# Transformer block: gated delta-rule attention, convolution branch, Strassen-Winograd feed-forward

A Trainium2 kernel in Tile, and a series of changes to it. Each change is traced through the code, then its result is given.

The kernel projects the normalised input tile by tile: `unit` loads a weight on the SyncE queue, and ScalarE and VectorE split it into `whi` and `wlo` for the three products of `split3` on TensorE. A stepped `queue` of heads, `glu` and `gate` generators interleaves these projections with the chunked recurrence of each head and the 31-tap convolution. While units run, `feed_one` prepares weight sums in DRAM: a SyncE copy into a slice of `sums`, then an accumulating DMA on the GpSimd queue. `pair` uses these sums for gate and up products with `f` of `F0` and above. The down projection uses seven products over `set1` to `set4`, with weight sums that `dsums` stores in `wsum`; dependency tracking, pool slots and `issue_after` edges order all of it.

## The inputs

The reference program's inputs, by name, type and shape:

~~~text
x: float32 [1, 512, 1024]
norm1_w: float32 [1, 1024]
w_in: float32 [1, 1024, 8208]
b_glu: float32 [1, 2048]
b_gates: float32 [1, 2048]
dn_conv_w: float32 [1, 4, 3072]
dn_A_log: float32 [1, 8]
dn_dt_bias: float32 [1, 8]
dn_norm_w: float32 [1, 128]
dn_w_o: float32 [1, 1024, 1024]
cm_dw_w: float32 [1, 31, 1024]
cm_dw_b: float32 [1, 1024]
cm_ln_w: float32 [1, 1024]
cm_ln_b: float32 [1, 1024]
cm_w_pw2: float32 [1, 1024, 1024]
cm_b_pw2: float32 [1, 1024]
w_out: float32 [1, 1024, 1024]
norm2_w: float32 [1, 1024]
ffn_w_gate_up: float32 [1, 1024, 5632]
ffn_w_down: float32 [1, 2816, 1024]
norm_f_w: float32 [1024]
~~~

## The kernel

This version passes the check below. Parts that the changes do not touch are left out, as marked.

~~~python
from contextlib import ExitStack, contextmanager, nullcontext
import concourse.bass as bass
from concourse import mybir
from concourse._compat import with_exitstack
F32 = mybir.dt.float32
F32R = mybir.dt.float32r
I32 = mybir.dt.int32
AF = mybir.ActivationFunctionType
ALU = mybir.AluOpType
PSUM = bass.MemoryType.PSUM
DRAM = bass.MemoryType.DRAM
P = 128
T = 512
NT = 4
D = 1024
KD = 8
H = 8
FF = 22
OFF = 1600
PAD = 416
PAD3 = 368
START = 84
ROUND = 40
EPS = 1e-6
@with_exitstack
def block_kernel(ctx, tc, a):
    nc = tc.nc
    V, S, G, PE = nc.vector, nc.scalar, nc.gpsimd, nc.tensor
    small = ctx.enter_context(tc.tile_pool(name="small", bufs=1))
    wp = ctx.enter_context(tc.tile_pool(name="wp", bufs=3))
    pas = ctx.enter_context(ExitStack())
    pa_ = pas.enter_context(tc.tile_pool(name="pA", bufs=1))
    keep = ctx.enter_context(ExitStack())
    kp = keep.enter_context(tc.tile_pool(name="keep", bufs=1))
    base = ctx.enter_context(tc.tile_pool(name="base", bufs=1, side="right"))
    hps = ctx.enter_context(ExitStack())
    hp = hps.enter_context(tc.tile_pool(name="hp", bufs=1, side="right"))
    dram = ctx.enter_context(tc.tile_pool(name="scr", bufs=2, space=DRAM))
    base.tile([P, PAD3], F32, name="pad")
    cst = base.tile([P, 7 * P + 18], F32, name="cst")
# ... lines 41 to 43 left out
    vec = small.tile([P, 90], F32, name="vec")
# ... lines 45 to 47 left out
    rowp = small.tile([P, 2, H], F32, name="rowp")
    c4w = small.tile([P, 24, 4], F32, name="c4w")
    c31w = small.tile([P, KD, 31], F32, name="c31w")
    half = small.tile([P, 1], F32, name="half")
    V.memset(half, -0.5)
    half4 = small.tile([P, NT], F32, name="half4")
    V.memset(half4, -0.5)
    root4 = base.tile([P, NT], F32, name="root4")
    V.memset(root4, 0.5)
    one = small.tile([P, 1], F32, name="one")
    V.memset(one, 1.0)
    epsc = base.tile([P, 1], F32, name="epsc")
    V.memset(epsc, EPS)
    hh = hp.tile([P, KD, T], F32R, name="hh")
    hl = hp.tile([P, KD, T], F32R, name="hl")
    hhk, hlk = ([t[:, k, :] for k in range(KD)] for t in (hh, hl))
    mark = {}
    def marked(b, kind="drain"):
        mark[b.ins.engine, kind] = b.ins
        return b
    @contextmanager
    def behind(only=None):
        with ExitStack() as st:
            for i in list(mark.values()):
                if only is None or i.engine == only:
                    st.enter_context(tc.issue_after(i))
            yield
    loads, start_feed = [], [False]
    last = [None]
    def unit(ap, pool=None):
        aps = ap if isinstance(ap, tuple) else (ap,)
        n = T * len(aps) if isinstance(ap, tuple) else 1024
        raw, hi, lo = ((pool or wp).tile([P, n if pool else 1024], t, name=x)[:, 0:n]
                       for t, x in ((F32, "raw"), (F32R, "whi"), (F32R, "wlo")))
        for i, p in enumerate(aps):
            loads.append(nc.sync.dma_start(raw[:, i * T:(i + 1) * T] if len(aps) > 1 else raw, p))
        if start_feed[0] and feed:
            feed_one(last[0])
        marked(S.activation(hi, raw, AF.Copy), "unit")
        marked(V.tensor_tensor(out=lo, in0=raw, in1=hi.bitcast(F32), op=ALU.subtract), "unit")
        return hi, lo
    def split3(ps, wt, xh, xl, first, last, mv=False):
        wh, wl = wt
        terms = ((wh, xh), (wh, xl), (wl, xh))
        for i, (w, m) in enumerate(terms):
            l, r = (m, w) if mv else (w, m)
            marked(PE.matmul(ps, l, r, start=first and i == 0, stop=last and i == 2))
    def col_tile(ps, ap, xh, xl):
        hi, lo = unit(ap)
        for k in range(KD):
            s = slice(k * P, (k + 1) * P)
            split3(ps, (hi[:, s], lo[:, s]), xh[k], xl[k], k == 0, k == KD - 1)
    psm = ctx.enter_context(tc.tile_pool(name="psm", bufs=3, space=PSUM))
    wbt, bat, swt, mrt = (kp.tile([P, T], F32, name="cv", bufs=KD) for _ in range(4))
    wbs = kp.tile([P, T], F32R, name="cv", bufs=KD)
    cv = [kp.tile([P, T], F32, name="cv", bufs=KD) for _ in range(KD)]
    tp = keep.enter_context(tc.tile_pool(name="tp", bufs=2))
    ph1 = ctx.enter_context(ExitStack())
    psg = ph1.enter_context(tc.tile_pool(name="psg", bufs=2, space=PSUM))
    psb = ph1.enter_context(tc.tile_pool(name="psb", bufs=1, space=PSUM))
    pst = ph1.enter_context(tc.tile_pool(name="pst", bufs=1, space=PSUM))
    psc = ph1.enter_context(tc.tile_pool(name="psc", bufs=1, space=PSUM))
    cs = []
    FK, F0 = FF // 2, 6
    sums = {n: dram.tile([FF - F0, P, T], F32, name=n, bufs=1) for n in ("s1", "s2", "s3", "s4")}
    gu = {n: a["wgu"][r * FF + F0:(r + 1) * FF][:, :, c * T:(c + 1) * T]
          for n, r, c in (("A11", 0, 0), ("A12", 0, 1), ("A21", 1, 0), ("A22", 1, 1))}
    feed = [("s1", 0)] + [w for p in range(FF - F0) for w in (("s3", p), ("s2", p), ("s1", p + 1), ("s4", p))]
    feed = [(*w, *{"s1": ("A21", gu["A22"]), "s3": ("A11", gu["A21"]), "s2": ("A11", sums["s1"]),
                   "s4": ("A12", sums["s2"])}[w[0]]) for w in feed if w[1] < FF - F0]
    fed = []
    def feed_one(behind_):
        n, p, m, other = feed.pop(0)
        with tc.issue_after(loads[-1].ins):
            nc.sync.dma_start(sums[n][p], gu[m][p])
        with tc.issue_after((fed[-1] if fed else behind_).ins):
            fed.append(nc.gpsimd.dma_start(sums[n][p], other[p], accum_op=ALU.add, max_dma_last_dim=2048))
    mrow = dram.tile([H, NT, P], F32, name="mrow", bufs=1)
    with tc.tile_pool(name="st", bufs=2) as st:
        st.tile([P, PAD], F32, name="pad", bufs=1)
        uh = st.tile([P, KD, T], F32R, name="uh", bufs=1)
        ul = st.tile([P, KD, T], F32R, name="ul", bufs=1)
        xt = st.tile([P, KD, T], F32, name="xt", bufs=1)
        wb = wbt[:, 0:P].rearrange("p (k c) -> p k c", k=KD)
        early = [[p.tile([P, 1024], dt, name=n, **kw) for dt, n in ((F32, "raw"), (F32R, "whi"), (F32R, "wlo"))]
                 for p, kw in ((wp, {}), (wp, {}), (st, {}), (st, {}))]
        nc.sync.dma_start(vec, a["vec"])
        nc.scalar.dma_start(ident, a["cst"][:, 0:P])
        def load(u, q):
            s = slice(256 * q, 256 * q + 256)
            nc.sync.dma_start(early[u][0][:, s], a["win"][(40, 32, 41, 33)[u]][:, s])
        for q in range(4):
            nc.sync.dma_start(xt[:, 2 * q, :], a["xt"][2 * q])
            load(0, q)
            nc.sync.dma_start(xt[:, 2 * q + 1, :], a["xt"][2 * q + 1])
            if q == 0:
                nc.sync.dma_start(wb, a["wba"])
            for u in (1, 2):
                load(u, q)
        xtok = pa_.tile([P, NT, D], F32, name="A")
        for n in range(NT):
            nc.sync.dma_start(xtok[:, n, :], a["x"][n])
        nc.sync.dma_start(early[3][0], a["win"][33])
        nc.gpsimd.dma_start(c4w, a["c4w"])
        prio = tc.cur_priority
        tc.cur_priority = prio + 300
        nc.sync.dma_start(cst[:, P:], a["cst"][:, P:])
        nc.sync.dma_start(rowp, a["rowp"])
        nc.sync.dma_start(c31w, a["c31w"])
        tc.cur_priority = prio
        wbhl = wbs[:, 0:2 * P].rearrange("p (k i c) -> p k i c", k=KD, i=2)
        wbh, wbl = wbhl[:, :, 0, :], wbhl[:, :, 1, :]
        V.tensor_copy(out=wbh, in_=wb)
        V.tensor_tensor(out=wbl, in0=wb, in1=wbh.bitcast(F32), op=ALU.subtract)
        bps = psg.tile([P, T], F32, name="g")
        eps_ = [p.tile([P, T], F32, name=n) for p, n in ((psm, "mm"), (psm, "mm"), (psm, "mm"), (psb, "b"))]
# ... lines 164 to 178 left out
        ss = st.tile([P, 2, NT], F32, name="rms_ss", bufs=1)
# ... lines 180 to 183 left out
        ps = psg.tile([P, 4, P], F32, name="g")
        for n in range(NT):
            PE.matmul(ps[:, n, :], ss[:, 1, n:n + 1].broadcast_to([P, P]), ident, start=True, stop=True)
        rsb = st.tile([P, T], F32, name="rsb", bufs=1)
# ... lines 188 to 194 left out
        def glu0(i):
            sg = tp.tile([P, T], F32, name="sg")
            V.tensor_tensor(out=sg, in0=eps_[2 * i], in1=rsb, op=ALU.mult)
            S.activation(sg, sg, AF.Sigmoid, bias=b_glu[:, 8 + i:9 + i])
            c = tp.tile([P, T + 30], F32, name="c", bufs=3)
            V.memset(c[:, 0:30], 0.0)
            V.tensor_tensor(out=c[:, 30:], in0=eps_[2 * i + 1], in1=rsb, op=ALU.mult)
            V.scalar_tensor_tensor(out=c[:, 30:], in0=c[:, 30:], scalar=b_glu[:, i:i + 1], in1=sg,
                                   op0=ALU.add, op1=ALU.mult)
            cs.append(c)
# ... lines 205 to 214 left out
        bap = psg.tile([P, 4, P], F32, name="g")
# ... lines 216 to 221 left out
        sm = base.tile([P, 7, NT, H], F32, name="sm")
# ... lines 223 to 245 left out
    gp = ph1.enter_context(tc.tile_pool(name="gp", bufs=1))
    Y = gp.tile([P, NT, P], F32, name="Y")
    Q1 = gp.tile([P, NT, 64], F32, name="Q1")
    Q2 = gp.tile([P, NT, 64], F32, name="Q2")
    X = gp.tile([P, NT, 64], F32, name="X")
    Xd = gp.tile([P, NT, 64], F32, name="Xd")
    Yd = gp.tile([P, NT, 32], F32, name="Yd")
    Yl = gp.tile([P, NT, 64], F32, name="Yl")
    Ye = gp.tile([P, NT, P], F32, name="Ye")
    for t in (X, Y, Q1, Q2, Xd, Yd, Yl, Ye):
        G.memset(t, 0.0)
    def proj(j):
        ps = psm.tile([P, T], F32, name="mm")
        hi, lo = unit(a["win"][j])
        for k in range(KD):
            s = slice(k * P, (k + 1) * P)
            if k:
                yield
            split3(ps, (hi[:, s], lo[:, s]), hh[:, k, :], hl[:, k, :], k == 0, k == KD - 1)
        return ps
    def conv4(j, name):
        ps = yield from proj(j)
        acc = tp.tile([P, T], F32, name="acc4")
        S.activation(acc, ps, AF.Copy, scale=c4w[:, j, 3:4])
        for k in (2, 1, 0):
            s = 3 - k
            marked(V.scalar_tensor_tensor(out=acc[:, s:], in0=ps[:, :T - s], scalar=c4w[:, j, k:k + 1],
                                          in1=acc[:, s:], op0=ALU.mult, op1=ALU.add))
        o = gp.tile([P, NT, P], F32, name=name, bufs=1 if name == "vT" else 3)
        marked(S.activation(o.rearrange("p n t -> p (n t)"), acc, AF.Silu))
        yield
        return o
    zall = pa_.tile([P, H, T], F32, name="A")
    junk = tp.tile([P, T], F32, name="pa", bufs=1)
    def tok(src, pool, tag):
        ps = pool.tile([P, 4, P], F32, name=tag)
        for n in range(NT):
            PE.transpose(ps[:, n, :], src[:, n, :], ident)
        return ps
    def decay(h):
        DT = gp.tile([P, NT, P], F32, name="DT", bufs=2)
        nc.sync.dma_start(DT.rearrange("p n t -> p (n t)"),
                          mrow[h].rearrange("n t -> (n t)").partition_broadcast(P))
        G.tensor_tensor(out=DT, in0=DT, in1=neg.rearrange("p (a t) -> p a t", a=1).broadcast_to([P, NT, P]),
                        op=ALU.add)
        for n in range(NT):
            S.activation(DT[:, n, :], DT[:, n, :], AF.Exp, bias=nmc[:, n, h:h + 1])
        return DT
    def front(h, kT, DT):
        sq = junk[:, 0:P]
        ss = gp.tile([P, 8, NT], F32, name="ss", bufs=5)
# ... lines 297 to 299 left out
        kd = gp.tile([P, 3, P], F32, name="kd", bufs=3)
# ... lines 301 to 308 left out
        ps = psg.tile([P, 4, P], F32, name="g")
        for n in range(NT):
            PE.matmul(ps[:, n, :], kT[:, n, :], kT[:, n, :], start=True, stop=True)
        Un = gp.tile([P, NT, P], F32, name="Un", bufs=3)
# ... lines 313 to 315 left out
        cp = gp.tile([P, NT, 32], F32, name="cp")
# ... lines 317 to 319 left out
        cc = gp.tile([P, NT, 16], F32, name="cc")
        S.activation(cc, cp[:, :, 0:16], AF.Copy, scale=mh1)
        V.scalar_tensor_tensor(out=cc, in0=cp[:, :, 16:32], scalar=mh2, in1=cc, op0=ALU.mult, op1=ALU.add)
        sc = dram.tile([8, 16, NT, 16], F32, name="sc")
        nc.sync.dma_start(sc.rearrange("b k n c -> (b k) n c"), cc)
        U = gp.tile([P, 16, NT, 16], F32, name="U", bufs=2)
# ... lines 326 to 328 left out
        Ud = gp.tile([P, NT, P], F32, name="Ud", bufs=3)
        G.tensor_tensor(out=Ud, in0=Un, in1=mc.rearrange("p (a t) -> p a t", a=1).broadcast_to([P, NT, P]),
                        op=ALU.mult)
        y = gp.tile([P, NT, 16], F32, name="y", bufs=3)
        S.copy(out=y, in_=idc.rearrange("p (a c) -> p a c", a=1).broadcast_to([P, NT, 16]))
        for k in range(15):
            w = 15 - k
            tm = gp.tile([P, NT, 16], F32, name="ytm")
# ... lines 337 to 340 left out
    def front2(kT, qT, vT, DT, ss):
        nk = ss[:, 5]
        ps = tok(vT, psg, "g")
        Vp = gp.tile([P, NT, P], F32, name="Vp", bufs=3)
        for n in range(NT):
            S.activation(Vp[:, n, :], ps[:, n, :], AF.Copy, scale=nk[:, n:n + 1])
        ps = psg.tile([P, 4, P], F32, name="g")
        for n in range(NT):
            PE.matmul(ps[:, n, :], kT[:, n, :], qT[:, n, :], start=True, stop=True)
        at = gp.tile([P, NT, P], F32, name="at", bufs=3)
        V.tensor_tensor(out=at, in0=ps, in1=DT, op=ALU.mult)
        qq = tp.tile([P, NT, P], F32, name="acc4")
        S.activation(qq, qT, AF.Square)
        ps = psg.tile([P, 4, P], F32, name="g")
# ... lines 355 to 358 left out
    def chain(h, kT, qT, ss, kd, b2, Un, Ud, Vp, at, yq, zs):
        sq = junk[:, 0:P]
        y = gp.tile([P, NT, 32], F32, name="yb")
        xc = gp.tile([P, NT, 32], F32, name="xc")
# ... lines 363 to 370 left out
        ps = psb.tile([P, 4, P], F32, name="b")
        for n in range(NT):
            PE.matmul(ps[:, n, 0:16], Ud[:, n, :], xc[:, n, 0:16], start=True, stop=True)
        Q0 = gp.tile([P, NT, 16], F32, name="Q0")
        S.activation(Q0, ps[:, :, 0:16], AF.Copy)
        yield 2
        ps = psb.tile([P, 4, P], F32, name="b")
# ... lines 378 to 391 left out
        ps = psb.tile([P, 4, P], F32, name="b")
# ... lines 393 to 400 left out
        ps = psb.tile([P, 4, P], F32, name="b")
# ... lines 402 to 411 left out
        ps = psb.tile([P, 4, P], F32, name="b")
# ... lines 413 to 416 left out
        ps = psb.tile([P, 4, P], F32, name="b")
# ... lines 418 to 421 left out
        o = gp.tile([P, NT, P], F32, name="o", bufs=3)
        Sp = None
        for n in range(NT):
            ps = pst.tile([P, 4, P], F32, name="st")
            if n == 0:
                R = Vp[:, 0, :]
            else:
                PE.matmul(ps[:, 0, :], kT[:, n, :], Sp, start=True, stop=True)
                PE.matmul(ps[:, 2, :], qT[:, n, :], Sp, start=True, stop=True)
                R = gp.tile([P, P], F32, name="R", bufs=3)
# ... lines 432 to 435 left out
            w = gp.tile([P, P], F32, name="w", bufs=2)
# ... lines 437 to 441 left out
            if n < NT - 1:
                Sn = gp.tile([P, P], F32, name="S", bufs=2)
# ... lines 444 to 450 left out
            else:
                Ae = gp.tile([P, P], F32, name="R", bufs=3)
# ... lines 453 to 463 left out
    def scaled(h, o, ss, zs):
        with behind():
            for n in range(NT):
                S.activation(o[:, n, :], o[:, n, :], AF.Copy, scale=ss[:, 4, n:n + 1])
    def finish(h, o, ss, zs):
        with behind():
            ps = tok(o, psb, "b")
            V.scalar_tensor_tensor(out=zs, in0=ps.rearrange("p n t -> p (n t)"), scalar=dnw,
                                   in1=zs, op0=ALU.mult, op1=ALU.mult)
    def glu(i):
        pb = yield from proj(40 + i)
        sg = tp.tile([P, T], F32, name="sg")
        marked(S.activation(sg, pb, AF.Sigmoid, bias=b_glu[:, 8 + i:9 + i]))
        yield
        pa = yield from proj(32 + i)
        c = tp.tile([P, T + 30], F32, name="c", bufs=3)
        V.memset(c[:, 0:30], 0.0)
        marked(V.scalar_tensor_tensor(out=c[:, 30:], in0=pa, scalar=b_glu[:, i:i + 1], in1=sg,
                                      op0=ALU.add, op1=ALU.mult))
        cs.append(c)
        yield
    sacc = tp.tile([P, T], F32, name="sacc", bufs=1)
    def conv31(i, c):
        acc = psc.tile([P, T], F32, name="cps")
        S.activation(acc, c[:, 0:T], AF.Identity, scale=c31w[:, i, 0:1], bias=dw_b[:, i:i + 1])
        for k in range(1, 31):
            V.scalar_tensor_tensor(out=acc, in0=c[:, k:k + T], scalar=c31w[:, i, k:k + 1], in1=acc,
                                   op0=ALU.mult, op1=ALU.add)
        S.activation(cv[i], acc, AF.Copy)
        if i == 1:
            V.tensor_tensor(out=sacc, in0=cv[0], in1=cv[1], op=ALU.add)
        elif i > 1:
            V.tensor_tensor(out=sacc, in0=sacc, in1=cv[i], op=ALU.add)
    sgd = [dram.tile([P, T], F32, name="sgd", bufs=16) for _ in range(16)]
    def gate(i):
        ps = yield from proj(48 + i)
        sg = tp.tile([P, T], F32, name="sg")
        marked(S.activation(sg, ps, AF.Sigmoid, bias=b_gate[:, i:i + 1]))
        nc.sync.dma_start(sgd[i], sg)
        yield
    def ln_mean():
        ps = psm.tile([P, T], F32, name="mm")
        PE.matmul(ps, ones, sacc, start=True, stop=True)
        mu = tp.tile([P, T], F32, name="pa", bufs=1)
        S.activation(mu, ps, AF.Copy, scale=1.0 / D)
        vacc = tp.tile([P, T], F32, name="sacc", bufs=1)
        for i in range(KD):
# ... lines 511 to 513 left out
            else:
                sq2 = tp.tile([P, T], F32, name="acc4")
# ... lines 516 to 518 left out
    def ln_norm(vacc):
        ps = psm.tile([P, T], F32, name="mm")
        PE.matmul(ps, ones, vacc, start=True, stop=True)
        rstd = tp.tile([P, T], F32, name="pa", bufs=1)
        S.activation(rstd, ps, AF.Sqrt, scale=1.0 / D, bias=epsc)
        V.reciprocal(out=rstd, in_=rstd)
        for i in range(KD):
            V.tensor_tensor(out=cv[i], in0=cv[i], in1=rstd, op=ALU.mult)
            S.activation(cv[i], cv[i], AF.Silu, scale=ln_w[:, i:i + 1], bias=ln_b[:, i:i + 1])
    queue = []
    def step():
        while queue:
            try:
                next(queue[0])
            except StopIteration:
                queue.pop(0)
                continue
            count[0] += 1
            if count[0] % ROUND == 0:
                background()
            return True
        return False
    def close():
        if ended and count[0] - ended[0][0] > ROUND - 8:
            if ended[0][1]:
                finish(*ended.pop(0)[2])
            else:
                scaled(*ended[0][2])
                ended[0][1] = True
    def gates(a, b):
        for i in range(a, b):
            close()
            yield from gate(i)
    def background():
        prio = tc.cur_priority
        tc.cur_priority = prio + OFF
        while len(convs) < len(cs):
            conv31(len(convs), cs[len(convs)])
            convs.append(1)
        tc.cur_priority = prio
    def decays():
        yield 2
        gps = psg.tile([P, 4, P], F32, name="g")
        fl = lambda t: t.rearrange("p n h -> p (n h)")
        for i, m in enumerate((tri, suf, ones, mid)):
            PE.matmul(gps[:, i, 0:32], m, fl(g), start=True, stop=True)
        S.activation(fl(egc), gps[:, 0, 0:32], AF.Exp)
        S.activation(fl(kdf), gps[:, 1, 0:32], AF.Exp)
        S.activation(fl(egl), gps[:, 2, 0:32], AF.Exp)
        V.tensor_scalar(out=negc, in0=egc, scalar1=-1.0, scalar2=None, op0=ALU.mult)
        V.tensor_scalar(out=fl(nmc), in0=gps[:, 3, 0:32], scalar1=-1.0, scalar2=None, op0=ALU.mult)
        mps = psg.tile([P, 4, P], F32, name="g")
        PE.matmul(mps[0:32, 0, :], fl(g), mid, start=True, stop=True)
        mr = mrt[0:32, 0:P]
        S.activation(mr, mps[0:32, 0, :], AF.Copy)
        for n in range(NT):
            nc.sync.dma_start(mrow[:, n, :], mr[n * H:(n + 1) * H])
        dts.append(decay(0))
    def head(h, done):
        k_ = yield from conv4(8 + h, "kT")
        close()
        q_ = yield from conv4(h, "qT")
        close()
        v = conv4(16 + h, "vT")
        for _ in range(2):
            next(v)
            yield
        DT = dts.pop(0)
        if h + 1 < H:
            dts.append(decay(h + 1))
        with behind(), tc.issue_after(last[0].ins) if h else nullcontext():
            ss, kd, b2, Un, Ud, y = front(h, k_, DT)
        v_ = yield from v
# ... lines 592 to 594 left out
        def second():
            Vp, at = front2(k_, q_, v_, DT, ss)
            done.append((h, k_, q_, ss, kd, b2, Un, Ud, Vp, at, y, z_))
            yield 0
        chains.append([count[0] + 5, second()])
        yield
    def others():
        for i in range(2, KD):
            yield from glu(i)
        yield from gates(0, 16)
    def take(n):
        for _ in range(n):
            if next(rest, 0) == 0:
                return
            yield
    done, ended, dts, convs, count, chains = [], [], [], [], [0], [[0, decays()]]
    rest = others()
    for h in range(H):
        queue.append(head(h, done))
        queue.append(take(8))
    queue.append(rest)
    nh = 0
    while step() or chains:
        start_feed[0] = count[0] >= 335
        if nh < H and count[0] >= START + ROUND * nh:
            chains.append([0, chain(*done[nh])])
            nh += 1
        for c in list(chains):
            if c[0] <= count[0] or not queue:
                with behind():
                    n = next(c[1], None)
                if n is None:
                    chains.remove(c)
                else:
                    c[0] = count[0] + n
    background()
    for _, sc, e in ended:
        if not sc:
            scaled(*e)
        finish(*e)
    ph1.close()
    psw = ctx.enter_context(tc.tile_pool(name="psw", bufs=5, space=PSUM))
    ph2 = ctx.enter_context(ExitStack())
    mp = ph2.enter_context(tc.tile_pool(name="mp", bufs=2))
    mp.tile([P, PAD], F32, name="pad", bufs=1)
    def gate_of(i):
        sg = mp.tile([P, T], F32, name="gsl", bufs=2)
        nc.sync.dma_start(sg, sgd[i])
        return sg
    def split(src):
        hi = mp.tile([P, T], F32R, name="yh", bufs=KD)
        lo = mp.tile([P, T], F32R, name="yl", bufs=KD)
        S.activation(hi, src, AF.Copy)
        V.tensor_tensor(out=lo, in0=src, in1=hi.bitcast(F32), op=ALU.subtract)
        return hi, lo
    mas = []
    oh, ol = zip(*[split(zall[:, k, :]) for k in range(KD)])
    for j in range(KD):
# ... lines 653 to 656 left out
        ps = psm.tile([P, T], F32, name="mm")
        col_tile(ps, a["wo"][j], oh, ol)
        ma = mp.tile([P, T], F32, name="ma", bufs=KD + 1)
        V.tensor_tensor(out=ma, in0=ps, in1=gate_of(j), op=ALU.mult)
        mas.append(ma)
    yh, yl = zip(*[split(cv[k]) for k in range(KD)])
    nw2 = mp.tile([P, D], F32, name="nw2", bufs=1)
    nc.gpsimd.dma_start(nw2, a["n2w"].partition_broadcast(P))
    mh, ml = [], []
    y1 = pa_.tile([P, NT, D], F32, name="A")
    for n in range(NT):
        nc.sync.dma_start(y1[:, n, :], a["x"][n])
    for j in range(KD):
        ps = psm.tile([P, T], F32, name="mm")
        col_tile(ps, a["wpw"][j], yh, yl)
        mb = tp.tile([P, T], F32, name="acc4")
        V.scalar_tensor_tensor(out=mb, in0=ps, scalar=b_pw2[:, j:j + 1], in1=gate_of(8 + j), op0=ALU.add, op1=ALU.mult)
        V.tensor_tensor(out=mb, in0=mb, in1=mas[j], op=ALU.add)
        mh.append(mp.tile([P, T], F32R, name="ma", bufs=KD + 1))
        ml.append(kp.tile([P, T], F32R, name="cv", bufs=KD))
        S.activation(mh[j], mb, AF.Copy)
        V.tensor_tensor(out=ml[j], in0=mb, in1=mh[j].bitcast(F32), op=ALU.subtract)
    ysp = [dram.tile([P, D], F32, name="ysp", bufs=NT) for _ in range(NT)]
    def tok_mm(wname, kts, xh, xl, post, between):
        for hf in range(2):
            acc = [psw.tile([P, T], F32, name="w") for _ in range(NT)]
            nu, tail = kts // 2, 3 if hf == 1 else 0
            def part(n, kp2, w):
                hi, lo = w
                ts = slice(n * P, (n + 1) * P)
                for kk in range(2):
                    k = 2 * kp2 + kk
                    s = slice(kk * 512, kk * 512 + 512)
                    split3(acc[n], (hi[:, s], lo[:, s]), xh[k][:, ts], xl[k][:, ts], k == 0, k == kts - 1, mv=True)
            for kp2 in range(nu - tail):
                w = unit(a[wname][hf, kp2])
                for n in range(NT):
                    part(n, kp2, w)
            start_feed[0] = not hf
            ws = [unit(a[wname][hf, kp2]) for kp2 in range(nu - tail, nu)]
            cs = slice(hf * 512, hf * 512 + 512)
            for n in range(NT):
                for i, w in enumerate(ws):
                    part(n, nu - tail + i, w)
                    if hf and n > 1 and i == 0:
                        between(n - 2)
                V.tensor_tensor(out=y1[:, n, cs], in0=acc[n], in1=y1[:, n, cs], op=ALU.add)
                post(hf, n, cs)
    def rms_half(ss, hf, n, cs, sq, last, y1=y1):
        S.activation(sq, y1[:, n, cs], AF.Square, scale=1.0 / 32, accum_out=ss[:, hf, n:n + 1])
        t = ss[:, 2, n:n + 1]
        G.tensor_scalar(out=t, in0=ss[:, hf, n:n + 1], scalar1=t if hf else EPS, scalar2=None, op0=ALU.add)
        if last:
            G.tensor_tensor(out=ss[:, 3, n:n + 1], in0=t, in1=half, op=ALU.pow)
    ss2 = mp.tile([P, 4, NT], F32, name="ss2", bufs=1)
    xs2 = mp.tile([P, NT, D], F32, name="xs2", bufs=1)
    def norm2(hf, n, cs):
        rms_half(ss2, hf, n, cs, tp.tile([P, T], F32, name="sg"), hf)
        if hf:
# ... lines 716 to 719 left out
            if n == NT - 1:
                transposes(2)
                for f in (0, FF):
                    first.append((psw.tile([P, T], F32, name="w"), unit(a["wgu"][f])))
# ... lines 724 to 726 left out
    def transposes(n):
        ts = slice(n * P, (n + 1) * P)
        for j in range(2):
            ps = psm.tile([P, 4, P], F32, name="mm")
            with behind(mybir.EngineType.PE):
                for c in range(4):
                    k = 4 * j + c
                    PE.transpose(ps[:, c, :], xs2[:, n, k * P:(k + 1) * P], ident)
            k4 = slice(4 * j, 4 * j + 4)
            S.activation(hh[:, k4, ts], ps, AF.Copy)
            V.tensor_tensor(out=hl[:, k4, ts], in0=ps, in1=hh[:, k4, ts].bitcast(F32), op=ALU.subtract)
    first = []
    def k_loop(ps, w, ts):
        for k in range(KD):
            s = slice(k * P, (k + 1) * P)
            split3(ps[:, ts], (w[0][:, s], w[1][:, s]), hh[:, k, ts], hl[:, k, ts], k == 0, k == KD - 1)
    tok_mm("wout", KD, mh, ml, norm2, transposes)
    ph2.close()
    keep.close()
    pas.close()
    TH, KH = T // 2, KD // 2
    t1, t2 = slice(0, TH), slice(TH, T)
    fp = ctx.enter_context(tc.tile_pool(name="fp", bufs=FF))
    fs = ctx.enter_context(tc.tile_pool(name="fs", bufs=1))
    fxs = ctx.enter_context(ExitStack())
    fx = fxs.enter_context(tc.tile_pool(name="fx", bufs=1))
    fqs = ctx.enter_context(ExitStack())
    fq = fqs.enter_context(tc.tile_pool(name="fq", bufs=1, side="right"))
    fms, set1 = [], [None] * FK
    def xsplit(hi, lo, src):
        S.activation(hi, src, AF.Copy)
        V.tensor_tensor(out=lo, in0=src, in1=hi.bitcast(F32), op=ALU.subtract)
    def tt(out, in0, in1, op, eng=V):
        return eng.tensor_tensor(out=out, in0=in0, in1=in1, op=op)
    def xset():
        return tuple(ff.tile([P, T], F32R, name=n, bufs=FK) for n in ("fh", "fl"))
    def hidden():
        fms.append(fp.tile([P, T], F32, name="fm"))
        return fms[-1]
    def operands(f):
        if f < FK:
            set1[f] = xset()
            hi, lo = (t[:, t1] for t in set1[f])
            xsplit(hi, lo, fms[f][:, t1])
            return
        b, fm = fms[f - FK], fms[f]
        s1 = fq.tile([P, TH], F32, name="s1")
        tt(s1, b[:, t2], fm[:, t2], ALU.subtract)
        hi, lo = (t[:, t2] for t in set1[f - FK])
        xsplit(hi, lo, s1)
        tt(b[:, t2], b[:, t1], b[:, t2], ALU.subtract, G)
        last[0] = tt(b[:, t1], s1, b[:, t1], ALU.subtract, G)
    wsum = [dram.tile([P, 4, T], F32, name="wsum", bufs=FK) for _ in range(FK)]
    def dsums(k):
        r = fs.tile([P, 4, T], F32, name="wst")
        nc.gpsimd.dma_start(r, a["wdn"][k].rearrange("p (i c) -> p i c", i=4))
        b11, b12, b21, b22 = (r[:, i, :] for i in range(4))
        tt(b22, b12, b22, ALU.add, G)
        tt(b12, b11, b12, ALU.add, G)
        tt(b11, b22, b11, ALU.add, G)
        tt(b21, b11, b21, ALU.add, G)
        nc.gpsimd.dma_start(wsum[k], r)
    for f in range(F0):
        start_feed[0] = f > 0
        if f % 2:
            dsums(f // 2)
        if f:
            pg, pu = (psm.tile([P, T], F32, name="mm") for _ in range(2))
            col_tile(pg, a["wgu"][f], hhk, hlk)
        else:
            pg, pu = first[0][0], first[1][0]
            k_loop(*first[0], slice(2 * P, T))
        sg = fq.tile([P, T], F32, name="cw", bufs=2)
        S.activation(sg, pg, AF.Silu)
        if f:
            col_tile(pu, a["wgu"][FF + f], hhk, hlk)
        else:
            k_loop(*first[1], slice(2 * P, T))
        tt(hidden(), pu, sg, ALU.mult)
    kl, kh = slice(0, KH), slice(KH, KD)
    xb = []
    for i, (ks, ts, eng) in enumerate(((kl, t1, V), (kl, t2, V), (kh, t2, V), (kh, t1, G))):
        xb.append(fx.tile([P, KH, TH], F32, name="xb%d" % i))
        tt(xb[i], hh[:, ks, ts].bitcast(F32), hl[:, ks, ts].bitcast(F32), ALU.add, eng)
    b11, b12, b22, b21 = xb
    tt(b11, b11, b12, ALU.subtract)
    last[0] = tt(b12, b22, b12, ALU.subtract, G)
    tt(b22, b22, b11, ALU.add)
    tt(b21, b22, b21, ALU.subtract)
    T2, T3, T4 = ([fq.tile([P, KH, TH], F32R, name="%s%d" % (n, i)) for n in ("th", "tl")] for i in range(3))
    xsplit(*T4, b21)
    S.activation(T2[0], b22, AF.Copy, scale=-1.0)
    V.scalar_tensor_tensor(out=T2[1], in0=b22, scalar=-1.0, in1=T2[0].bitcast(F32), op0=ALU.mult, op1=ALU.subtract)
    xsplit(*T3, b12)
    B11, B21, B22 = ([t[:, ks, ts] for t in (hh, hl)] for ks, ts in ((kl, t1), (kh, t1), (kh, t2)))
    T1 = [t[:, kl, t2] for t in (hh, hl)]
    def hprod(ps, w, i, x):
        for k in range(KH):
            c = slice(i * T + k * P, i * T + k * P + P)
            split3(ps, (w[0][:, c], w[1][:, c]), x[0][:, k, :], x[1][:, k, :], k == 0, k == KH - 1)
    bank = lambda: psw.tile([P, T], F32, name="w")
    bank2 = lambda: psm.tile([P, T], F32, name="mm")
    def pair(f):
        z = [bank() for _ in range(4)] if f % 2 == 0 else [bank(), bank2(), bank2(), bank2()]
        s = lambda n: sums[n][f - F0]
        w = unit(a["wgu"][f])
        w46 = unit((a["wgu"][FF + f][:, T:], s("s2")))
        hprod(z[0][:, t1], w, 0, B11)
        hprod(z[1][:, t1], w, 1, B21)
        hprod(z[2][:, t1], w46, 0, T4)
        w37 = unit((s("s4"), s("s3")))
        hprod(z[0][:, t2], w46, 1, T2)
        cw = fq.tile([P, T], F32, name="cw", bufs=2)
        S.copy(out=cw[:, t1], in_=z[0][:, t1])
        u = fq.tile([P, TH], F32, name="cu")
        tt(u, cw[:, t1], z[0][:, t2], ALU.add)
        hprod(z[1][:, t2], w37, 0, B22)
        w5 = unit((s("s1"),))
        hprod(z[3][:, t1], w37, 1, T3)
        v = fq.tile([P, TH], F32, name="cv2")
        tt(v, u, z[3][:, t1], ALU.add)
        if f == F0:
            xsplit(*T1, b11)
        hprod(z[2][:, t2], w5, 0, T1)
        tt(cw[:, t2], u, z[2][:, t2], ALU.add)
        fm = hidden()
        tt(fm.rearrange("p (i t) -> p i t", i=2), z[2].rearrange("p (i t) -> p i t", i=2),
           v.rearrange("p (a t) -> p a t", a=1).broadcast_to([P, 2, TH]), ALU.add)
        tt(cw, cw, z[1], ALU.add)
        S.activation(cw, cw, AF.Silu)
        V.scalar_tensor_tensor(out=fm, in0=fm, scalar=-1.0, in1=cw, op0=ALU.mult, op1=ALU.mult)
    fxd = False
    for f in range(F0, FF):
        pair(f)
        if not fxd:
            fxs.close()
            ff = ctx.enter_context(tc.tile_pool(name="ff", bufs=FK))
            fxd = True
        if f % 2 and f // 2 < FK:
            dsums(f // 2)
        if f < 2 * F0:
            operands(f - F0)
        operands(f)
    fqs.close()
    hps.close()
    dp = ctx.enter_context(tc.tile_pool(name="dp", bufs=2, side="right"))
    nfw = dp.tile([P, D], F32, name="nfw", bufs=1)
    nc.gpsimd.dma_start(nfw, a["nfw"].partition_broadcast(P))
    y2 = dp.tile([P, NT, D], F32, name="y2", bufs=1)
    ss3 = dp.tile([P, 5, NT], F32, name="ss3", bufs=1)
    o0 = [dp.tile([P, T], F32, name="o0", bufs=2) for _ in range(2)]
    c1, c2 = slice(0, T), slice(T, D)
    def squares(hf, n, cs, last=False):
        rms_half(ss3, hf, n, cs, dp.tile([P, T], F32, name="rms_sq", bufs=1)[:, 0:cs.stop - cs.start], last, y2)
    def scaled_out(n, cs, eng):
        o = dp.tile([P, T], F32, name="o1")
        V.scalar_tensor_tensor(out=o, in0=y2[:, n, cs], scalar=ss3[:, 3, n:n + 1], in1=nfw[:, cs],
                               op0=ALU.mult, op1=ALU.mult)
        eng.dma_start(a["out"][n][:, cs], o)
    def first_half(n):
        squares(0, n, c1)
        G.tensor_tensor(out=o0[n], in0=y2[:, n, c1], in1=nfw[:, c1], op=ALU.mult)
    def out(n):
        S.activation(o0[n], o0[n], AF.Copy, scale=ss3[:, 3, n:n + 1])
        nc.scalar.dma_start(a["out"][n][:, c1], o0[n])
        scaled_out(n, c2, nc.sync)
    def add(n, cs, what, op=ALU.add, eng=V):
        tt(y2[:, n, cs], y2[:, n, cs], what, op, eng)
    def prods(w, i, x, j, accs, first, last):
        ws, xs = slice(i * T, i * T + T), [slice(j * TH + n * P, j * TH + n * P + P) for n in range(2)]
        for acc, ts in zip(accs, xs):
            split3(acc, (w[0][:, ws], w[1][:, ws]), x[0][:, ts], x[1][:, ts], first, last, mv=True)
    def two(weights, xs, banks, then, also=()):
        also = list(also)
        for k in range(FK):
            w = unit(weights(k))
            if also:
                with tc.issue_after(loads[-1].ins):
                    nc.sync.dma_start(*also.pop(0))
            for i in range(2):
                prods(w, i, xs[k], i, banks[2 * i:2 * i + 2], k == 0, k == FK - 1)
            if k > 1:
                then(k - 2)
        then(FK - 2)
        then(FK - 1)
    def set_2(k):
        set2.append(xset())
        xsplit(*set2[k], fms[k])
    def set_3(k):
        set3.append(xset())
        xsplit(*set3[k], fms[FK + k])
        tt(fms[k][:, t1], fms[FK + k][:, t1], fms[k][:, t1], ALU.add, G)
    def set_4(k):
        if k % 2 == 0:
            set4.append(xset())
        hi, lo = (t[:, k % 2 * TH:k % 2 * TH + TH] for t in set4[k // 2])
        xsplit(hi, lo, fms[k][:, t1])
    wd = lambda k, i: a["wdn"][k][:, i * T:(i + 1) * T]
    wt = lambda k, i: wsum[k][:, {1: 1, 2: 0, 3: 3, 4: 2}[i], :]
    set2, set3, set4 = [], [], []
    p1, p5 = [bank() for _ in range(2)], [bank() for _ in range(2)]
    two(lambda k: (wd(k, 0), wt(k, 1)), set1, p1 + p5, set_2, [(y2[:, n, :], ysp[n]) for n in range(NT)])
    u = [dp.tile([P, T], F32, name="u") for _ in range(2)]
    for n in range(2):
# ... lines 931 to 933 left out
        add(n, c1, u[n], eng=G)
    p6, p7 = [bank(), bank2()], [bank2(), bank2()]
    two(lambda k: (wt(k, 2), wt(k, 3)), set2, p6 + p7, set_3)
    for n in range(2):
        tt(u[n], u[n], p6[n], ALU.add)
        add(n, c2, u[n], ALU.subtract, G)
        v = dp.tile([P, T], F32, name="v")
        tt(v, u[n], p7[n], ALU.add)
        add(2 + n, c1, v, eng=G)
        add(2 + n, c2, v, ALU.subtract, G)
    p4, p2 = [bank() for _ in range(2)], [bank() for _ in range(2)]
    two(lambda k: (wd(k, 2), wt(k, 4)), set3, p2 + p4, set_4)
    p3 = [bank(), bank2()]
    ws = []
    for k2 in range((FK + 1) // 2):
        ws.append(unit(tuple(wd(k, 3) for k in range(2 * k2, min(2 * k2 + 2, FK)))))
    def part(k, n, ps, c, cw, first, last):
        w, x, j = ws[k // 2], set4[k // 2], k % 2
        cs, ts = slice(j * T + c, j * T + c + cw), slice(j * TH + n * P, j * TH + n * P + P)
        split3(ps, (w[0][:, cs], w[1][:, cs]), x[0][:, ts], x[1][:, ts], first, last, mv=True)
    K0 = 2 * (len(ws) - 3)
    for k in range(K0):
        for n in range(2):
            part(k, n, p3[n], 0, T, k == 0, n == 1 and k == K0 - 1)
        if k < 2:
            add(2 + k, c1, p4[k])
            squares(0, 2 + k, c1)
            squares(1, 2 + k, c2, True)
        elif k < 4:
            add(k - 2, c1, p2[k - 2])
            for cs, eng in ((c1, nc.scalar), (c2, nc.sync)):
                scaled_out(k, cs, eng)
            first_half(k - 2)
    for k in range(K0, FK):
        part(k, 0, p3[0], 0, T, False, k == FK - 1)
    add(0, c2, p3[0])
    squares(1, 0, c2, True)
    add(1, c2, p3[1])
    for c, b in ((0, bank), (256, bank2)):
        ps = b()[:, c:c + 256]
        for k in range(K0, FK):
            part(k, 1, ps, c, 256, k == K0, k == FK - 1)
        cs = slice(T + c, T + c + 256)
        add(1, cs, ps)
        squares(4 if c else 1, 1, cs, c)
        if not c:
            out(0)
# ... lines 981 to 1016 left out
def kernel(**inputs):
# ... lines 1018 to 1024 left out
    for name, v in _layout(inputs).items():
        arrays[f"in_{name}_dram"] = v
        aps[name] = nc.dram_tensor(f"in_{name}_dram", v.shape, _mybir.dt.from_np(v.dtype), kind="ExternalInput").ap()
    aps["out"] = nc.dram_tensor("out_0_dram", (NT, P, D), _mybir.dt.float32, kind="ExternalOutput").ap()
# ... lines 1029 to 1033 left out
~~~

## The check

Each version is built for the chip and then run in the instruction-level simulator with its race detector on. The run must end, and the outputs must be finite and agree with the reference within bounds. A version can fail by a data race (a PSUM bank conflict among them), a semaphore race, a deadlock, NaN or inf, wrong values, a read of memory that it has not written, or a refusal by the build. The simulator fills memory that was never written with NaN and refuses most reads of bytes that still belong to an earlier tile. Tile gives a tile its slot at its first write; tiles of one tag take their slots in the order in which the code first writes them, while other ready work may be reordered; a deadlock over slots is found when the kernel is built.

## Change 1, to the kernel above

~~~diff
--- before.py
+++ after.py
@@ -82,7 +82,7 @@
         for i, p in enumerate(aps):
             loads.append(nc.sync.dma_start(raw[:, i * T:(i + 1) * T] if len(aps) > 1 else raw, p))
         if start_feed[0] and feed:
-            feed_one(last[0])
+            feed_one()
         marked(S.activation(hi, raw, AF.Copy), "unit")
         marked(V.tensor_tensor(out=lo, in0=raw, in1=hi.bitcast(F32), op=ALU.subtract), "unit")
         return hi, lo
@@ -108,20 +108,24 @@
     pst = ph1.enter_context(tc.tile_pool(name="pst", bufs=1, space=PSUM))
     psc = ph1.enter_context(tc.tile_pool(name="psc", bufs=1, space=PSUM))
     cs = []
-    FK, F0 = FF // 2, 6
+    FK, F0 = FF // 2, 10
     sums = {n: dram.tile([FF - F0, P, T], F32, name=n, bufs=1) for n in ("s1", "s2", "s3", "s4")}
     gu = {n: a["wgu"][r * FF + F0:(r + 1) * FF][:, :, c * T:(c + 1) * T]
           for n, r, c in (("A11", 0, 0), ("A12", 0, 1), ("A21", 1, 0), ("A22", 1, 1))}
     feed = [("s1", 0)] + [w for p in range(FF - F0) for w in (("s3", p), ("s2", p), ("s1", p + 1), ("s4", p))]
     feed = [(*w, *{"s1": ("A21", gu["A22"]), "s3": ("A11", gu["A21"]), "s2": ("A11", sums["s1"]),
                    "s4": ("A12", sums["s2"])}[w[0]]) for w in feed if w[1] < FF - F0]
-    fed = []
-    def feed_one(behind_):
-        n, p, m, other = feed.pop(0)
-        with tc.issue_after(loads[-1].ins):
-            nc.sync.dma_start(sums[n][p], gu[m][p])
-        with tc.issue_after((fed[-1] if fed else behind_).ins):
-            fed.append(nc.gpsimd.dma_start(sums[n][p], other[p], accum_op=ALU.add, max_dma_last_dim=2048))
+    fed, begun = [], []
+    def feed_one(n=1):
+        for _ in range(n):
+            if feed:
+                w, p, m, other = feed.pop(0)
+                with tc.issue_after(loads[-1].ins):
+                    nc.sync.dma_start(sums[w][p], gu[m][p])
+                begun.append((sums[w][p], other[p]))
+        while len(begun) > (2 if feed else 0):
+            with tc.issue_after((fed[-1] if fed else last[0]).ins):
+                fed.append(nc.gpsimd.dma_start(*begun.pop(0), accum_op=ALU.add, max_dma_last_dim=2048))
     mrow = dram.tile([H, NT, P], F32, name="mrow", bufs=1)
     with tc.tile_pool(name="st", bufs=2) as st:
         st.tile([P, PAD], F32, name="pad", bufs=1)
@@ -775,21 +779,26 @@
         hi, lo = (t[:, t2] for t in set1[f - FK])
         xsplit(hi, lo, s1)
         tt(b[:, t2], b[:, t1], b[:, t2], ALU.subtract, G)
-        last[0] = tt(b[:, t1], s1, b[:, t1], ALU.subtract, G)
+        tt(b[:, t1], b[:, t2], fm[:, t2], ALU.add, G)
     wsum = [dram.tile([P, 4, T], F32, name="wsum", bufs=FK) for _ in range(FK)]
     def dsums(k):
         r = fs.tile([P, 4, T], F32, name="wst")
-        nc.gpsimd.dma_start(r, a["wdn"][k].rearrange("p (i c) -> p i c", i=4))
+        with tc.issue_after(fed[-1].ins):
+            nc.gpsimd.dma_start(r, a["wdn"][k].rearrange("p (i c) -> p i c", i=4))
         b11, b12, b21, b22 = (r[:, i, :] for i in range(4))
         tt(b22, b12, b22, ALU.add, G)
         tt(b12, b11, b12, ALU.add, G)
         tt(b11, b22, b11, ALU.add, G)
         tt(b21, b11, b21, ALU.add, G)
         nc.gpsimd.dma_start(wsum[k], r)
+    nk = [0]
+    def dsums_to(f):
+        while nk[0] < FK and f > 3 * nk[0] // 2:
+            dsums(nk[0])
+            nk[0] += 1
     for f in range(F0):
         start_feed[0] = f > 0
-        if f % 2:
-            dsums(f // 2)
+        dsums_to(f)
         if f:
             pg, pu = (psm.tile([P, T], F32, name="mm") for _ in range(2))
             col_tile(pg, a["wgu"][f], hhk, hlk)
@@ -862,11 +871,9 @@
             fxs.close()
             ff = ctx.enter_context(tc.tile_pool(name="ff", bufs=FK))
             fxd = True
-        if f % 2 and f // 2 < FK:
-            dsums(f // 2)
-        if f < 2 * F0:
-            operands(f - F0)
-        operands(f)
+        dsums_to(f)
+        for i in [i for i in range(F0) if i // 2 == f - F0] + [f]:
+            operands(i)
     fqs.close()
     hps.close()
     dp = ctx.enter_context(tc.tile_pool(name="dp", bufs=2, side="right"))
@@ -900,7 +907,7 @@
         also = list(also)
         for k in range(FK):
             w = unit(weights(k))
-            if also:
+            if also and k > FK - 6:
                 with tc.issue_after(loads[-1].ins):
                     nc.sync.dma_start(*also.pop(0))
             for i in range(2):
@@ -915,7 +922,7 @@
     def set_3(k):
         set3.append(xset())
         xsplit(*set3[k], fms[FK + k])
-        tt(fms[k][:, t1], fms[FK + k][:, t1], fms[k][:, t1], ALU.add, G)
+        tt(fms[k][:, t1], fms[FK + k][:, t1], fms[k][:, t1], ALU.subtract, G)
     def set_4(k):
         if k % 2 == 0:
             set4.append(xset())
@@ -935,7 +942,7 @@
     p6, p7 = [bank(), bank2()], [bank2(), bank2()]
     two(lambda k: (wt(k, 2), wt(k, 3)), set2, p6 + p7, set_3)
     for n in range(2):
-        tt(u[n], u[n], p6[n], ALU.add)
+        tt(u[n], u[n], p6[n], ALU.subtract)
         add(n, c2, u[n], ALU.subtract, G)
         v = dp.tile([P, T], F32, name="v")
         tt(v, u[n], p7[n], ALU.add)
~~~

The change raises `F0` to 10, holds accumulating DMAs in `begun`, places `dsums` after `fed[-1]`, re-times `dsums`, `operands` and the `ysp` loads, and rewrites `b[:, t1]`. Two things are to be checked: whether every `sums` slice has its accumulate issued before `pair` loads it, and whether the sign of `b[:, t1]` agrees with the subtractions in `set_3` and of `p6`.

The printed yields alone carry `count[0]` to 424, so the stepped loop leaves `start_feed[0]` true. Units of `wo` (8), `wpw` (8), `tok_mm` (4 and 1) and `f` = 1 to 9 (18) then make 39 calls of `unit` before `pair(10)`, each with a call of `feed_one` while `feed` has entries. Pair p loads `s("s2")` after 40 + 4p of these. `begun` keeps two back, so at least 38 + 4p accumulates are issued, or all 48 once `feed` is empty; pair p needs at most the first 4p + 5. `begun` is first in, first out, so s1 precedes s2 and s2 precedes s4. At `dsums(0)`, `fed` already holds at least 19 entries: those of 21 calls, less the two held back.

Let a1, a2 be the halves of `fms[k]` and c1, c2 those of `fms[FK + k]`. The old `b[:, t1]` was a2 - c2 - a1; the new one is (a1 - a2) + c2, its negative apart from rounding. `set_3` subtracts it from c1, giving the former sum. `p6` is linear in it, so subtracting `p6[n]` equals the former addition.

`dsums_to` reaches `dsums(10)` at `f` = 16, and `operands(11)` finds `set1[0]`, filled at `f` = 10. The four `ysp` loads are all popped at `k` = 6 to 9 of the first `two`.

Verdict: it passes the check.

Result: the version passed the check.

## Change 2, on top of change 1

~~~diff
--- before.py
+++ after.py
@@ -871,9 +871,11 @@
             fxs.close()
             ff = ctx.enter_context(tc.tile_pool(name="ff", bufs=FK))
             fxd = True
-        dsums_to(f)
-        for i in [i for i in range(F0) if i // 2 == f - F0] + [f]:
-            operands(i)
+        if f % 2 and f // 2 < FK:
+            dsums(f // 2)
+        if f < 2 * F0:
+            operands(f - F0)
+        operands(f)
     fqs.close()
     hps.close()
     dp = ctx.enter_context(tc.tile_pool(name="dp", bufs=2, side="right"))
~~~

The change puts back, in the `pair` loop only, the earlier calls of `dsums(f // 2)` and `operands(f - F0)`, while `F0` stays 10 and the first loop keeps `dsums_to`. Two things are to be checked: whether `wsum[0]` to `wsum[10]` all hold their right sums after both loops, and whether `operands` fills `set1[f - FK]` before its use and takes `fh` and `fl` slots without a wait cycle.

In the first loop `f` ends at 9, and `f > 3 * nk[0] // 2` admits `dsums(0)` to `dsums(5)`, the last at `f` = 8. In the `pair` loop odd `f` from 11 to 21 calls `dsums(5)` to `dsums(10)`. Only `wsum[5]` is stored twice. The second call reloads `a["wdn"][5]` into a new `wst` and adds in place there, never in `wsum`, so it stores the same values. The one `wst` slot makes each load wait for the preceding store. All eleven entries are right.

At `f` = 10 + i, for i = 0 to 9, `operands(i)` runs and then `operands(10 + i)`. `operands(10)` fills `set1[10]` at `f` = 10. `operands(11 + j)` finds `set1[j]` filled one trip earlier, before it overwrites `fms[j]`; `operands(21)` finds `set1[10]`.

That makes 11 pairs of `fh` and `fl` for `FK` = 11 slots, so none waits. `set2[j]` is first written after the products with `set1[0]` to `set1[j + 2]`, or all of them at the end. Earlier reads have therefore freed the j + 1 slots required, and no wait faces forward.

Verdict: it passes the check.

Result: the version passed the check.

## Change 3, on top of change 1

~~~diff
--- before.py
+++ after.py
@@ -779,7 +779,7 @@
         hi, lo = (t[:, t2] for t in set1[f - FK])
         xsplit(hi, lo, s1)
         tt(b[:, t2], b[:, t1], b[:, t2], ALU.subtract, G)
-        tt(b[:, t1], b[:, t2], fm[:, t2], ALU.add, G)
+        last[0] = tt(b[:, t1], s1, b[:, t1], ALU.subtract, G)
     wsum = [dram.tile([P, 4, T], F32, name="wsum", bufs=FK) for _ in range(FK)]
     def dsums(k):
         r = fs.tile([P, 4, T], F32, name="wst")
~~~

The change makes `operands` compute `b[:, t1]` as `s1` minus its old value, in place of `b[:, t2]` plus `fm[:, t2]`, and stores the instruction in `last[0]`. Two things are to be checked: whether `last[0]` and `s1` remain valid for every later use, and whether the sign of `b[:, t1]` agrees with the subtractions in `set_3` and of `p6`.

`feed_one` reads `last[0]` only while `fed` is empty. The units of `wo`, `wpw` and `tok_mm` call it 21 times before `operands` first runs, so `fed` is filled and the new assignment has no reader there; the heads have ended. `s1` has one slot in `fq`. The GpSimd subtraction becomes its last reader, and the next `s1` on VectorE waits for that read, which depends only on earlier code. Both stay valid.

Let a1, a2 be the halves of `fms[k]` and c1, c2 those of `fms[FK + k]`. The version it starts from stores x = a1 - a2 + c2 in `b[:, t1]`. The changed line stores `s1` minus a1, which is a2 - c2 - a1 = -x.

Both consumers keep their subtraction. `set_3` now forms c1 + x where c1 - x was meant. `set2` carries -x, so `p6` changes sign, and `tt(u[n], u[n], p6[n], ALU.subtract)` adds the product it had to remove. `u[n]` is off by twice that product. `v` carries this into both column halves of `y2[:, 2 + n]`, where no `p3` term arrives. The output holds finite, wrong numbers.

Verdict: it gives wrong values.

Result: the version gave wrong values.

~~~text
output 0 (1, 512, 1024): relative error 1.240e+00 (under 2e-2 is asked for); farthest at (0, 204, 753): 125.51790618896484 for -65.69001007080078
~~~

## Change 4, to the kernel above

~~~diff
--- before.py
+++ after.py
@@ -615,7 +615,7 @@
     queue.append(rest)
     nh = 0
     while step() or chains:
-        start_feed[0] = count[0] >= 335
+        start_feed[0] = count[0] >= 340
         if nh < H and count[0] >= START + ROUND * nh:
             chains.append([0, chain(*done[nh])])
             nh += 1
@@ -692,7 +692,6 @@
                 w = unit(a[wname][hf, kp2])
                 for n in range(NT):
                     part(n, kp2, w)
-            start_feed[0] = not hf
             ws = [unit(a[wname][hf, kp2]) for kp2 in range(nu - tail, nu)]
             cs = slice(hf * 512, hf * 512 + 512)
             for n in range(NT):
@@ -787,7 +786,6 @@
         tt(b21, b11, b21, ALU.add, G)
         nc.gpsimd.dma_start(wsum[k], r)
     for f in range(F0):
-        start_feed[0] = f > 0
         if f % 2:
             dsums(f // 2)
         if f:
~~~

The change starts the feed at count 340 in place of 335 and drops the two later assignments of `start_feed[0]`, in `tok_mm` and in the loop over `F0`. Two things are to be checked: whether every `sums` slice is copied and accumulated before `pair` loads it, and whether the feed DMAs added among the last units of `tok_mm` and `norm2` close no cycle of waits.

With `F0` = 6 there are 16 slices of four sums, 64 entries of `feed`. The printed yields carry `count[0]` to 424, past 340, so `start_feed[0]` ends the stepped loop true and nothing later clears it. Units of `wo` (8), `wpw` (8), `tok_mm` (4 and 4), `norm2` (2) and `f` = 1 to 5 (10) make 36 calls before `pair(6)`, besides those inside the loop. Pair p loads `s("s2")` after at least 37 + 4p calls, or all 64 once `feed` is empty, and needs at most the first 4p + 5 entries. Each call writes the copy and its accumulate together, so every slice is complete first in code order, and the load depends on the accumulate's write.

The three tail units of `tok_mm` and the two of `norm2` now each add a DRAM copy behind `loads[-1]`, the unit's own load, and an accumulate behind `fed[-1]`. Neither takes a `wp` slot. The copy follows a load whose slot is freed by splits and products written earlier. `first` is loaded only after all `part` calls of the tail. Before `pair`, only the feed's own accumulates read `sums`, each after the entries it needs, so every wait points to earlier code and no circle forms.

Verdict: it passes the check.

Result: the version passed the check.

## Change 5, on top of change 1

~~~diff
--- before.py
+++ after.py
@@ -108,7 +108,7 @@
     pst = ph1.enter_context(tc.tile_pool(name="pst", bufs=1, space=PSUM))
     psc = ph1.enter_context(tc.tile_pool(name="psc", bufs=1, space=PSUM))
     cs = []
-    FK, F0 = FF // 2, 10
+    FK, F0 = FF // 2, 6
     sums = {n: dram.tile([FF - F0, P, T], F32, name=n, bufs=1) for n in ("s1", "s2", "s3", "s4")}
     gu = {n: a["wgu"][r * FF + F0:(r + 1) * FF][:, :, c * T:(c + 1) * T]
           for n, r, c in (("A11", 0, 0), ("A12", 0, 1), ("A21", 1, 0), ("A22", 1, 1))}
@@ -922,7 +922,7 @@
     def set_3(k):
         set3.append(xset())
         xsplit(*set3[k], fms[FK + k])
-        tt(fms[k][:, t1], fms[FK + k][:, t1], fms[k][:, t1], ALU.subtract, G)
+        tt(fms[k][:, t1], fms[FK + k][:, t1], fms[k][:, t1], ALU.add, G)
     def set_4(k):
         if k % 2 == 0:
             set4.append(xset())
@@ -942,7 +942,7 @@
     p6, p7 = [bank(), bank2()], [bank2(), bank2()]
     two(lambda k: (wt(k, 2), wt(k, 3)), set2, p6 + p7, set_3)
     for n in range(2):
-        tt(u[n], u[n], p6[n], ALU.subtract)
+        tt(u[n], u[n], p6[n], ALU.add)
         add(n, c2, u[n], ALU.subtract, G)
         v = dp.tile([P, T], F32, name="v")
         tt(v, u[n], p7[n], ALU.add)
~~~

The change sets `F0` back to 6 and turns two subtractions, in `set_3` and of `p6` from `u[n]`, into additions. Two things are to be checked: whether the longer feed through `begun` accumulates every `sums` slice before `pair` loads it, and whether those additions agree with the sign that `operands` gives `b[:, t1]`.

With `F0` = 6, `feed` has 64 entries. The stepped loop leaves `start_feed[0]` true, since its printed yields reach 424. Units of `wo`, `wpw` and `tok_mm` make 21 calls and `f` = 1 to 5 make 10 more. Pair p loads `s("s2")` after at least 32 + 4p calls, or all 64 once `feed` is empty; with two held in `begun`, at least 30 + 4p accumulates are issued, or all 64 once `feed` is empty. It needs at most the first 4p + 5, so the feed holds.

Let a1, a2 be the halves of `fms[k]` and c1, c2 those of `fms[FK + k]`. `operands` still runs `tt(b[:, t1], b[:, t2], fm[:, t2], ALU.add, G)` and stores x = a1 - a2 + c2. The version it starts from takes x away in both consumers: c1 - x for `set4`, and `u[n]` minus `p6[n]`, the product of x.

The changed lines form c1 + x and `u[n]` plus `p6[n]`. Each `u[n]` is wrong by twice `p6[n]`. `v` adds `p7` to it and enters both halves of `y2[:, 2 + n]`, while `p3` reaches only rows 0 and 1 and uses other weights. Nothing cancels the error, and the output is finite but wrong.

Verdict: it gives wrong values.

Result: the version gave wrong values.

~~~text
output 0 (1, 512, 1024): relative error 1.240e+00 (under 2e-2 is asked for); farthest at (0, 204, 753): 125.5179443359375 for -65.69001007080078
~~~

## Change 6, on top of change 4

~~~diff
--- before.py
+++ after.py
@@ -746,12 +746,11 @@
     TH, KH = T // 2, KD // 2
     t1, t2 = slice(0, TH), slice(TH, T)
     fp = ctx.enter_context(tc.tile_pool(name="fp", bufs=FF))
-    fs = ctx.enter_context(tc.tile_pool(name="fs", bufs=1))
     fxs = ctx.enter_context(ExitStack())
     fx = fxs.enter_context(tc.tile_pool(name="fx", bufs=1))
     fqs = ctx.enter_context(ExitStack())
     fq = fqs.enter_context(tc.tile_pool(name="fq", bufs=1, side="right"))
-    fms, set1 = [], [None] * FK
+    fms, set1 = [], []
     def xsplit(hi, lo, src):
         S.activation(hi, src, AF.Copy)
         V.tensor_tensor(out=lo, in0=src, in1=hi.bitcast(F32), op=ALU.subtract)
@@ -764,7 +763,7 @@
         return fms[-1]
     def operands(f):
         if f < FK:
-            set1[f] = xset()
+            set1.append(xset())
             hi, lo = (t[:, t1] for t in set1[f])
             xsplit(hi, lo, fms[f][:, t1])
             return
@@ -775,19 +774,7 @@
         xsplit(hi, lo, s1)
         tt(b[:, t2], b[:, t1], b[:, t2], ALU.subtract, G)
         last[0] = tt(b[:, t1], s1, b[:, t1], ALU.subtract, G)
-    wsum = [dram.tile([P, 4, T], F32, name="wsum", bufs=FK) for _ in range(FK)]
-    def dsums(k):
-        r = fs.tile([P, 4, T], F32, name="wst")
-        nc.gpsimd.dma_start(r, a["wdn"][k].rearrange("p (i c) -> p i c", i=4))
-        b11, b12, b21, b22 = (r[:, i, :] for i in range(4))
-        tt(b22, b12, b22, ALU.add, G)
-        tt(b12, b11, b12, ALU.add, G)
-        tt(b11, b22, b11, ALU.add, G)
-        tt(b21, b11, b21, ALU.add, G)
-        nc.gpsimd.dma_start(wsum[k], r)
     for f in range(F0):
-        if f % 2:
-            dsums(f // 2)
         if f:
             pg, pu = (psm.tile([P, T], F32, name="mm") for _ in range(2))
             col_tile(pg, a["wgu"][f], hhk, hlk)
@@ -853,18 +840,32 @@
         tt(cw, cw, z[1], ALU.add)
         S.activation(cw, cw, AF.Silu)
         V.scalar_tensor_tensor(out=fm, in0=fm, scalar=-1.0, in1=cw, op0=ALU.mult, op1=ALU.mult)
-    fxd = False
+    wsum = [dram.tile([P, 4, T], F32, name="wsum", bufs=FK) for _ in range(FK)]
+    def dsums(k):
+        r = fs.tile([P, 4, T], F32, name="wst")
+        with tc.issue_after(last[0].ins):
+            nc.gpsimd.dma_start(r, a["wdn"][k].rearrange("p (i c) -> p i c", i=4))
+        b11, b12, b21, b22 = (r[:, i, :] for i in range(4))
+        tt(b22, b12, b22, ALU.add, G)
+        tt(b12, b11, b12, ALU.add, G)
+        tt(b11, b22, b11, ALU.add, G)
+        tt(b21, b11, b21, ALU.add, G)
+        nc.gpsimd.dma_start(wsum[k], r)
+    ff, nk = None, 0
     for f in range(F0, FF):
         pair(f)
-        if not fxd:
+        if ff is None:
             fxs.close()
             ff = ctx.enter_context(tc.tile_pool(name="ff", bufs=FK))
-            fxd = True
-        if f % 2 and f // 2 < FK:
-            dsums(f // 2)
-        if f < 2 * F0:
-            operands(f - F0)
+            fss = ctx.enter_context(ExitStack())
+            fs = fss.enter_context(tc.tile_pool(name="fs", bufs=1))
+            for i in range(F0):
+                operands(i)
         operands(f)
+        while nk < FK and f >= F0 + 5 * nk // 3:
+            dsums(nk)
+            nk += 1
+    fss.close()
     fqs.close()
     hps.close()
     dp = ctx.enter_context(tc.tile_pool(name="dp", bufs=2, side="right"))
~~~

The change moves `dsums` into the `pair` loop behind `last[0]`, opens `fs` after `fx` closes, calls the first `F0` `operands` together, and appends to `set1`. Two things are to be checked: whether the edge from `last[0]` and the life of `fs` leave `wst` free of a wait cycle, and whether the condition on `nk` calls `dsums` for every `k` below `FK`.

`last[0]` holds the GpSimd subtraction into `b12` at the first `dsums`, and from `f` = 11 the last one of `operands`. Both are written earlier and neither waits on `wst`. `fs` opens after `fx` closes and has one slot. Each new `wst` load waits for the preceding store to `wsum`, which depends only on its own adds. `fss.close()` follows the last call, so this place has no circle.

The calls run under `while nk < FK and f >= F0 + 5 * nk // 3:` with `F0` = 6. For `nk` = 0 to 10 the thresholds are 6, 7, 9, 11, 12, 14, 16, 17, 19, 21 and 22. The loop `for f in range(F0, FF):` ends at `f` = 21. `dsums(9)` runs in that last trip, and `nk` stops at 10. `dsums(10)` is never called, so nothing writes `wsum[10]`.

The first call of `two` takes `(wd(k, 0), wt(k, 1))` for `k` = 0 to 10. At `k` = 10 its unit loads `wsum[10][:, 1, :]` into `raw`. That DRAM was never written, so the whole slice is NaN.

Verdict: it produces NaN or inf.

Result: the version produced NaN or inf.

~~~text
NonfiniteError: wsum_6693 has 65536 nan elements, 100%
~~~

## Change 7, on top of change 1

~~~diff
--- before.py
+++ after.py
@@ -783,8 +783,7 @@
     wsum = [dram.tile([P, 4, T], F32, name="wsum", bufs=FK) for _ in range(FK)]
     def dsums(k):
         r = fs.tile([P, 4, T], F32, name="wst")
-        with tc.issue_after(fed[-1].ins):
-            nc.gpsimd.dma_start(r, a["wdn"][k].rearrange("p (i c) -> p i c", i=4))
+        nc.gpsimd.dma_start(r, a["wdn"][k].rearrange("p (i c) -> p i c", i=4))
         b11, b12, b21, b22 = (r[:, i, :] for i in range(4))
         tt(b22, b12, b22, ALU.add, G)
         tt(b12, b11, b12, ALU.add, G)
~~~

The change removes the `issue_after(fed[-1].ins)` edge from the load of `wst` in `dsums`. Two things are to be checked: whether the single `wst` slot is still loaded, summed and stored in order for each `k`, and whether the accumulates into `sums` still complete before `pair` loads them, with no cycle of waits, when that load may be issued earlier.

`fs` has one `wst` slot. The load for k + 1 may write it only after `nc.gpsimd.dma_start(wsum[k], r)` has read it. The four adds read what the load wrote and then one another's results, and the store depends on all four. The removed edge only placed the load behind `fed[-1]` on the queue and carried no data, so load, sum and store keep their order for every `k`.

The accumulates come from `unit` through `feed_one`, which is untouched: at least 39 calls precede `pair(10)`, two are held back, and pair p needs at most the first 4p + 5. Each accumulate waits for the SyncE copy of its slice, and each `pair` load depends on the accumulate's completion. That is the wait that the Trainium skill's page "DMA: Bandwidth & Descriptors" asks for.

An earlier `wst` load needs only its slot and the input `a["wdn"]`. Before `two`, no copy, accumulate or unit load depends on `wst`, and `wsum` is first read in `two`. With every dependency pointing to earlier code, no circle arises.

Verdict: it passes the check.

Result: the version passed the check.

## Change 8, on top of change 1

~~~diff
--- before.py
+++ after.py
@@ -108,7 +108,7 @@
     pst = ph1.enter_context(tc.tile_pool(name="pst", bufs=1, space=PSUM))
     psc = ph1.enter_context(tc.tile_pool(name="psc", bufs=1, space=PSUM))
     cs = []
-    FK, F0 = FF // 2, 10
+    FK, F0 = FF // 2, 6
     sums = {n: dram.tile([FF - F0, P, T], F32, name=n, bufs=1) for n in ("s1", "s2", "s3", "s4")}
     gu = {n: a["wgu"][r * FF + F0:(r + 1) * FF][:, :, c * T:(c + 1) * T]
           for n, r, c in (("A11", 0, 0), ("A12", 0, 1), ("A21", 1, 0), ("A22", 1, 1))}
~~~

The change sets `F0` back to 6 and leaves the rest of the version, including `begun`, `dsums_to` and the paired `operands` calls, as it is. Two things are to be checked: whether every `sums` slice has its held-back accumulate issued before `pair` loads it, and whether the loops still fill all of `set1` and `wsum` before each is read.

With `F0` = 6, `sums` has 16 slices per name and `feed` 64 entries. The printed yields take `count[0]` to 424, so the stepped loop ends with `start_feed[0]` true. `wo`, `wpw` and `tok_mm` make 21 calls of `feed_one`, and `f` = 1 to 5 make 10. Pair p loads `s("s2")` after at least 32 + 4p calls, or all 64 once `feed` is empty. Two entries stay in `begun`, so at least 30 + 4p accumulates are issued, or all 64 once `feed` is empty, against at most 4p + 5 required. The call that empties `feed` issues the last ones through `while len(begun) > (2 if feed else 0):`, long before pair 15.

`operands` runs for 0, 1, 6 at `f` = 6, for 2, 3, 7 at 7, for 4, 5, 8 at 8, then for 9 and 10. All of `set1` is filled before `operands(11)` uses `set1[0]`, and its 11 tiles fit the `FK` = 11 slots.

`dsums_to` calls k = 0 to 3 at `f` = 1, 2, 4, 5, and k = 4 to 10 at 7, 8, 10, 11, 13, 14, 16. `fed` already has at least 19 entries at the first. `wsum` is complete before `two` reads it.

Verdict: it passes the check.

Result: the version passed the check.
